# A change to a kernel

A Trainium2 kernel in Tile. Each change is traced through the code before it is run; then its result is given, and at the end why.

## The inputs

From the reference program:

~~~python
D_MODEL = 1024
BATCH = 1
SEQ = 1024
DEPTH = 2
D_INNER = 2 * D_MODEL
D_MLSTM = D_INNER // 2
D_RET = D_INNER - D_MLSTM
N_HEADS_MLSTM = 4
N_HEADS_RET = 4
HD_M = D_MLSTM // N_HEADS_MLSTM
HD_R = D_RET // N_HEADS_RET
CONV_K = 4
CHUNK = 64
EPS = 1e-6
ROPE_BASE = 10000.0
D_IN_PROJ = 5 * D_MLSTM + 2 * N_HEADS_MLSTM + 4 * D_RET
kernel_name = 'hybrid_mlstm_retention_parallel_heads'
_drawn_inputs = setup_inputs
def setup_inputs(seed: int = 0) -> dict:
    key = jax.random.key(seed)
    ks = jax.random.split(key, 16)
    f32 = jnp.float32
    x = jax.random.normal(ks[0], (BATCH, SEQ, D_MODEL), f32)
    c = jax.random.normal(ks[1], (BATCH, D_MODEL), f32)
    offset = jax.random.randint(ks[2], (BATCH, 1), 0, 4096, dtype=jnp.int32)
    positions = offset + jnp.arange(SEQ, dtype=jnp.int32)[None, :]
    w_ada = jax.random.normal(ks[3], (DEPTH, D_MODEL, 3 * D_MODEL), f32) * (0.5 * D_MODEL ** -0.5)
    b_ada = jax.random.normal(ks[4], (DEPTH, 3 * D_MODEL), f32) * 0.02
    norm_g = 1.0 + 0.02 * jax.random.normal(ks[5], (DEPTH, D_MODEL), f32)
    w_in = jax.random.normal(ks[6], (DEPTH, D_MODEL, D_IN_PROJ), f32) * (D_MODEL ** -0.5)
    conv_w = jax.random.normal(ks[7], (DEPTH, CONV_K, 2 * D_MLSTM), f32) * (CONV_K ** -0.5)
    conv_b = jax.random.normal(ks[8], (DEPTH, 2 * D_MLSTM), f32) * 0.02
    b_igate = jax.random.normal(ks[9], (DEPTH, N_HEADS_MLSTM), f32) * 0.1
    b_fgate = (jnp.linspace(3.0, 6.0, N_HEADS_MLSTM, dtype=f32)[None, :]
               + 0.1 * jax.random.normal(ks[10], (DEPTH, N_HEADS_MLSTM), f32))
    gn_m = 1.0 + 0.02 * jax.random.normal(ks[11], (DEPTH, D_MLSTM), f32)
    gn_r = 1.0 + 0.02 * jax.random.normal(ks[12], (DEPTH, D_RET), f32)
    w_out = jax.random.normal(ks[13], (DEPTH, D_INNER, D_MODEL), f32) * (D_INNER ** -0.5)
    final_g = 1.0 + 0.02 * jax.random.normal(ks[14], (D_MODEL,), f32)
    return {'x': x, 'c': c, 'positions': positions, 'w_ada': w_ada, 'b_ada': b_ada,
            'norm_g': norm_g, 'w_in': w_in, 'conv_w': conv_w, 'conv_b': conv_b,
            'b_igate': b_igate, 'b_fgate': b_fgate, 'gn_m': gn_m, 'gn_r': gn_r,
            'w_out': w_out, 'final_g': final_g}
def setup_inputs(seed=0):
    import zlib
    import numpy as np
    out = dict(_drawn_inputs(seed))
    spreads = {}
    factors = {'norm_g': 6.316,
     'conv_b': 64.0,
     'b_igate': 200.0,
     'gn_m': 22.254,
     'gn_r': 8.0,
     'final_g': 24.489}
    for name, (base, spread) in spreads.items():
        noise = np.random.default_rng([zlib.crc32(name.encode()), seed]).standard_normal(out[name].shape)
        drawn = base * np.exp(spread * noise) if base else spread * noise
        out[name] = __import__('jax').numpy.asarray(drawn.astype(out[name].dtype))
    for name, factor in factors.items():
        out[name] = (out[name] * factor).astype(out[name].dtype)
    return out
~~~

## The kernel

This version passes the check below. Parts that the changes do not touch are left out, as marked.

~~~python
import math
from contextlib import ExitStack
import numpy as np
import concourse.bass as bass
import concourse.tile as tile
from concourse import mybir
from concourse.masks import make_identity
from concourse._compat import with_exitstack
F32 = mybir.dt.float32
F32R = mybir.dt.float32r
I32 = mybir.dt.int32
AF = mybir.ActivationFunctionType
# ... lines 13 to 15 left out
P = 128
D = 1024
T = 1024
DEPTH = 2
HD = 256
NH = 4
KT = D // P
HALF = 512
CH = 256
NCH = T // CH
EPS = 1e-6
OFF_MQ, OFF_MK, OFF_MV, OFF_MO, OFF_MZ, OFF_I = 0, 1024, 2048, 3072, 4096, 5120
OFF_RQ, OFF_RK, OFF_RV, OFF_RZ = 5128, 6152, 7176, 8200
MAG_Q = 1.5 * 2.0 ** 17
MAG_I = 1.5 * 2.0 ** 23
BIG = 1e30
GAMMA = [1.0 - 2.0 ** (-5.0 - h) for h in range(NH)]
# ... lines 33 to 42 left out
        for tt in range(2):
# ... lines 44 to 55 left out
def tile_hybrid_trunk(ctx, tc, x, c, positions, w_ada, b_ada, norm_g, w_in, conv_w, conv_b,
                      b_igate, b_fgate, gn_m, gn_r, w_out, final_g, consts, out):
    nc = tc.nc
    V, A, G, PE, Q = nc.vector, nc.scalar, nc.gpsimd, nc.tensor, nc.sync
    x = x[0]
    out = out[0]
    cst = ctx.enter_context(tc.tile_pool(name="cst", bufs=1))
    big = ctx.enter_context(tc.tile_pool(name="big", bufs=60))
    wrk = ctx.enter_context(tc.tile_pool(name="wrk", bufs=2))
    dpool = ctx.enter_context(tc.tile_pool(name="dram", bufs=1, space=DRAM))
    pp = ctx.enter_context(tc.tile_pool(name="pp", bufs=2, space=PSUM))
    pa = ctx.enter_context(tc.tile_pool(name="pa", bufs=4, space=PSUM))
    uid = [0]
# ... lines 69 to 71 left out
    def bt(dt=F32, n=512):
        return big.tile([P, n], dt, tag="b", name=nm("b"))
    def wt(tag, n, bufs, dt=F32):
        return wrk.tile([P, n], dt, tag=tag, bufs=bufs, name=nm(tag))
    def ps_a():
        return pa.tile([P, 512], F32, tag="a", name=nm("pa"))
    def ps_p():
# ... lines 79 to 84 stand in the diff
        PE.matmul(o, lt[1], rt[0], start=False, stop=stop)
    ident = cst.tile([P, P], F32, tag="ident", name="ident")
    make_identity(nc, ident)
    ones = cst.tile([P, P], F32, tag="ones", name="ones")
    V.memset(ones, 1.0)
    mhalf = cst.tile([P, 4], F32, tag="mhalf", name="mhalf")
# ... lines 91 to 98 left out
    ydr = [[[dpool.tile([2, P, HALF], F32, name=f"ydr{l}_{h}_{i}") for i in range(2)] for h in range(8)]
           for l in range(DEPTH)]
    mdr = [dpool.tile([NH, T], F32, name=f"mdr{l}") for l in range(DEPTH)]
    cols, gsh = [], []
    def load_cols(l):
# ... lines 104 to 110 left out
        pt = ps_a()
# ... lines 112 to 120 left out
    for l in range(DEPTH):
        cols.append(load_cols(l))
        gsh.append(cst.tile([P, 2, KT], F32, tag=f"gsh{l}", name=f"gsh{l}"))
# ... lines 124 to 127 left out
    pt = ps_a()
    PE.transpose(pt[:, 0:8], crow[0:8, :], ident[0:8, 0:8])
    cact = cst.tile([P, KT], F32, tag="cact", name="cact")
    cth = cst.tile([P, KT], F32, tag="cth", name="cth")
    A.activation(cth, pt[:, 0:8], AF.Tanh, scale=0.5)
    V.scalar_tensor_tensor(cact, cth, 1.0, pt[:, 0:8], ALU.add, ALU.mult)
    V.tensor_scalar(cact, cact, 0.5, None, ALU.mult)
    def finish_gsh(l, k, psh, psc):
        cl = cols[l][0]
        V.tensor_tensor(gsh[l][:, 1, k:k + 1], psh, cl[:, 104 + k:105 + k], ALU.add)
# ... lines 138 to 155 stand in the diff
        for k in range(KT):
            raw = wt("raw", 512, 3)
            Q.dma_start(raw, w_ada[l, k * P:(k + 1) * P, c0:c0 + 512])
            if k == 0:
                V.tensor_scalar(acc, raw, cact[:, 0:1], None, ALU.mult)
# ... lines 161 to 209 stand in the diff
        for p in range(KT // kk):
            raw = wt("raw", 512, 3)
            Q.dma_start(raw.rearrange("p (a b) -> p a b", a=kk),
                        src[p * kk * P:(p + 1) * kk * P, c0:c0 + n].rearrange("(a p) b -> p a b", p=P))
            wH, wL = wt("wH", 512, 5, F32R), wt("wL", 512, 5, F32R)
            A.copy(wH, raw)
            G.tensor_tensor(wL, raw, f(wH), ALU.subtract)
# ... lines 217 to 229 stand in the diff
        for i in range(2):
            pi = wt("acc", 512, 4, I32)
            Q.dma_start(pi, positions[0:1, i * HALF:(i + 1) * HALF].to_broadcast([P, HALF]))
            ang = wt("th", 512, 4)
            V.tensor_copy(ang, pi)
# ... lines 235 to 237 left out
            a2 = ang
# ... lines 239 to 250 left out
            for which, sh in ((1, 0.0), (0, 0.25)):
                tmp = bt()
                if sh:
                    V.tensor_scalar(turn, turn, sh, None, ALU.add)
                V.tensor_scalar(rnd, turn, MAG_I, -MAG_I, ALU.add, ALU.add)
                V.tensor_tensor(tmp, turn, rnd, ALU.subtract)
# ... lines 257 to 263 stand in the diff
        r3 = raw.rearrange("p (k g) -> p k g", k=KT)
        gH, gL = wt("wgH", KT * 36, 1, F32R), wt("wgL", KT * 36, 1, F32R)
        V.memset(f(gH), 0.0)
        V.memset(f(gL), 0.0)
        gH3 = gH.rearrange("p (k g) -> p k g", k=KT)
        gL3 = gL.rearrange("p (k g) -> p k g", k=KT)
# ... lines 270 to 307 stand in the diff
            V.tensor_tensor_scan(mx[0:4], on4[0:4], uh[0:4], prev.get("mx", 0.0), ALU.mult, ALU.max)
            Q.dma_start(mdr[l][:, half * HALF:(half + 1) * HALF], mx[0:4])
            V.tensor_copy(T4[64:68], mx[0:4])
# ... lines 311 to 316 stand in the diff
            V.tensor_copy(C4[:, half * 4:(half + 1) * 4],
                          pt.rearrange("p (t k h) -> p t k h", t=4, k=4)[:, :, :, 0:4])
        ME = wt("ME", 16, 1)
        M4 = ME.rearrange("p (h j) -> p h j", h=4)
        Q.dma_start(M4, mdr[l].rearrange("h (j c) -> h j c", c=CH)[:, :, CH - 1:CH].rearrange("h j o -> o h j")
                    .to_broadcast([P, 4, 4]))
        eul = wt("eul", 64, 1)
        eul4 = eul.rearrange("p (h t o) -> p h t o", h=4, o=2)
        V.memset(eul, 0.0)
        A.activation(eul4[:, :, :, 0], C4[:, :, 1, :].rearrange("p t h -> p h t"), AF.Exp)
        eH, eL = wt("eH", 64, 1, F32R), wt("eL", 64, 1, F32R)
# ... lines 328 to 330 left out
        em3 = em.rearrange("p (h t) -> p h t", h=4)
# ... lines 332 to 335 left out
        wi = wd[:, 0:24].rearrange("p (h j t) -> p h j t", h=4, j=3)
        we = wd[:, 24:48].rearrange("p (h j t) -> p h j t", h=4, j=3)
        dc = wd[:, 48:56].rearrange("p (h j) -> p h j", h=4)
        for h in range(NH):
            me = M4[:, h, 0:3].unsqueeze(2).to_broadcast([P, 3, 2])
            V.tensor_tensor(wi[:, h], me, C4[:, 2:8, 2, h].rearrange("p (j t) -> p j t", t=2), ALU.subtract)
# ... lines 342 to 372 stand in the diff
                j = half * 2 + jj
                for tt in range(2):
                    o = pt[:, jj * 512 + tt * HD:jj * 512 + (tt + 1) * HD]
# ... lines 376 to 381 stand in the diff
                for tt in range(2):
                    o = pt[:, jj * 512 + tt * HD:jj * 512 + (tt + 1) * HD]
                    if ml:
                        s = gt["eul4"][:, h, 2 * j + tt, 0:1]
                    else:
                        s = kc[:, C_GS + 2 * h + tt:C_GS + 2 * h + tt + 1]
                    A.activation(vH3[:, tt, 0:HD], o, AF.Copy, scale=s)
                    V.scalar_tensor_tensor(vL3[:, tt, 0:HD], o, s, f(vH3[:, tt, 0:HD]), ALU.mult, ALU.subtract)
                if ml:
                    for dst, src in ((vH3, gt["eH"]), (vL3, gt["eL"])):
# ... lines 392 to 398 stand in the diff
    def conv_silu(l, hg, which, m, pt):
        cl = cols[l][0]
        ct = which * 8 + hg * 2 + m
        for half in range(2):
            lo = half * HALF
            acc = wt("acc", 512, 4)
            A.activation(acc, pt[:, lo:lo + HALF], AF.Identity, bias=cl[:, 8 + ct:9 + ct],
                         scale=cl[:, 24 + 48 + ct:25 + 48 + ct])
            for d in range(1, 4):
                wcol = cl[:, 24 + 16 * (3 - d) + ct:25 + 16 * (3 - d) + ct]
                s = d if half == 0 else 0
                V.scalar_tensor_tensor(acc[:, s:], pt[:, lo + s - d:lo + HALF - d], wcol, acc[:, s:], ALU.mult, ALU.add)
            th = wt("th", 512, 4)
            A.activation(th, acc, AF.Tanh, scale=0.5)
# ... lines 413 to 418 stand in the diff
                continue
            if kt[j] is None:
                kH, kL = bt(F32R), bt(F32R)
                kt[j] = (kH.rearrange("p (a b) -> p a b", a=2), kL.rearrange("p (a b) -> p a b", a=2))
            pt = ps_a()
            for tt in range(2):
                PE.transpose(pt[:, tt * P:(tt + 1) * P], src[:, jj * CH + tt * P:jj * CH + (tt + 1) * P], ident)
# ... lines 426 to 432 stand in the diff
            else:
# ... lines 434 to 454 stand in the diff
            s, u = wt("acc", 512, 4), wt("acc", 512, 4)
# ... lines 456 to 462 stand in the diff
            a, b = wt("th", 512, 4), wt("th", 512, 4)
            V.tensor_tensor(a, p1[:, sl], sinT[half], ALU.mult)
            V.tensor_tensor(b, p1[:, sl], cosT[half], ALU.mult)
            V.tensor_tensor(s, s, a, ALU.subtract)
            V.tensor_tensor(u, u, b, ALU.add)
            for m, src in ((0, s), (1, u)):
                t2 = (bt(F32R), bt(F32R))
# ... lines 470 to 514 stand in the diff
                if j > 0:
                    pi = ps_a()
                    for dt in range(2):
                        qq = qT[dt][half]
                        mm3(pi[:, 0:W], (qq[0][:, ts], qq[1][:, ts]), (state[0][:, dt, 0:W], state[1][:, dt, 0:W]),
# ... lines 520 to 547 stand in the diff
                    else:
                        A.copy(nd3[:, tt, 0:W], po[:, 0:W])
# ... lines 550 to 557 stand in the diff
            for tt in range(2):
                V.bn_stats(st6[:, 6 * tt:6 * tt + 6], src[tt])
                V.bn_aggr(mv3[:, tt, :], st6[:, 6 * tt:6 * tt + 6])
            va = wt("va", 2, 2)
            rs = wt("rsd", 2, 2)
            if ml:
# ... lines 564 to 566 left out
                V.tensor_tensor(q, q, gt["em3"][:, h, 2 * j:2 * j + 2], ALU.max)
# ... lines 568 to 570 left out
                V.tensor_scalar(va, va, EPS, None, ALU.add)
                G.tensor_tensor(rs, va, mhalf[:, 0:2], ALU.pow)
                V.tensor_tensor(rs, rs, q, ALU.mult)
            else:
                V.tensor_tensor(va, mv3[:, :, 1], kc[:, C_EPS + 2 * h:C_EPS + 2 * h + 2], ALU.add)
# ... lines 576 to 585 stand in the diff
                    PE.transpose(py[:, ct * CH + tt * P:ct * CH + (tt + 1) * P], n3[:, tt, ct * P:(ct + 1) * P], ident)
            y = wt("th", 512, 4)
            for ct in range(2):
                V.scalar_tensor_tensor(y[:, ct * CH:(ct + 1) * CH], py[:, ct * CH:(ct + 1) * CH], gn_col(l, hg, ct),
# ... lines 590 to 596 stand in the diff
        else:
            banks = [ps_a() for _ in range(4)]
        for k in range(16):
            raw = wt("raw", 512, 3)
            Q.dma_start(raw, w_out[l, k * P:(k + 1) * P, cc * 512:(cc + 1) * 512])
            wH, wL = wt("wH", 512, 5, F32R), wt("wL", 512, 5, F32R)
            split_to((wH, wL), raw)
            if yT[half][k] is None:
                yr = wt("acc", 512, 4)
                Q.dma_start(yr, ydr[l][k // 2][half][k % 2])
                y2 = (bt(F32R), bt(F32R))
                split_to(y2, yr)
                yT[half][k] = y2
            yH, yL = yT[half][k]
# ... lines 611 to 616 stand in the diff
            srcx = x[row * P:(row + 1) * P] if l == 0 else xdr[row]
            Q.dma_start(xr, srcx[:, cc * 512:(cc + 1) * 512])
            tmp = wt("th", 512, 4)
            V.tensor_tensor(tmp, banks[tt], gb[cc], ALU.mult)
            V.tensor_tensor(xr, xr, tmp, ALU.add)
            if l < DEPTH - 1:
                Q.dma_start(xdr[row][:, cc * 512:(cc + 1) * 512], xr)
            A.activation(tmp, xr, AF.Square, accum_out=ss[tt][:, cc:cc + 1])
            xnew[tt][cc] = xr
    def row_rstd(ss, tag):
        s = cst.tile([P, 4], F32, tag=tag, bufs=2, name=nm("s"))
        for tt in range(4):
            V.tensor_tensor(s[:, tt:tt + 1], ss[tt][:, 0:1], ss[tt][:, 1:2], ALU.add)
        rs = cst.tile([P, 4], F32, tag=tag + "r", bufs=2, name=nm("rs"))
# ... lines 631 to 637 stand in the diff
        for tt in range(4):
            row = half * 4 + tt
            for cc in range(2):
                xr = bt()
                Q.dma_start(xr, x[row * P:(row + 1) * P, cc * 512:(cc + 1) * 512])
# ... lines 643 to 680 stand in the diff
            fg = []
            for cc in range(2):
                t = bt()
                Q.dma_start(t, final_g[cc * 512:(cc + 1) * 512].unsqueeze(0).to_broadcast([P, 512]))
                fg.append(t)
        for half in range(2):
# ... lines 687 to 702 stand in the diff
_OUTS = [((1, T, D), 'float32')]
def kernel(**inputs):
    import numpy as _np
    import concourse.bacc as _bacc
# ... lines 707 to 709 left out
    for name in _INS:
        a = _np.ascontiguousarray(inputs[name])
        arrays[f"in_{name}_dram"] = a
        args.append(nc.dram_tensor(f"in_{name}_dram", a.shape, mybir.dt.from_np(a.dtype), kind="ExternalInput").ap())
    a = shape_constants()
    arrays["in_consts_dram"] = a
    args.append(nc.dram_tensor("in_consts_dram", a.shape, mybir.dt.from_np(a.dtype), kind="ExternalInput").ap())
    for i, (shape, dtype) in enumerate(_OUTS):
        dt = mybir.dt.from_np(_np.dtype(dtype))
        args.append(nc.dram_tensor(f"out_{i}_dram", shape, dt, kind="ExternalOutput").ap())
# ... lines 720 to 724 left out
~~~

## The check

Each version is built for the chip and then run in the instruction-level simulator with its race detector on. The run must end, and the outputs must be finite and agree with the reference within bounds. A version can fail by a data race, a semaphore race, a deadlock, NaN or inf, wrong values, a read of memory that it has not written, or a refusal by the build. The simulator fills memory that was never written with NaN and refuses most reads of bytes that still belong to an earlier tile. Tile gives a tile its slot at its first write; tiles of one tag take their slots in the order in which the code first writes them, while other ready work may be reordered; a deadlock over slots is found when the kernel is built. The race detector takes semaphore waits and drains, with what follows from them, as order. Queue order serves between TensorE's matmuls and transposes, except in the row-tile case below; on another engine it does not order a compute instruction's write after an earlier compute instruction's read, whatever the distance. It also counts as data races, when nothing orders them, two engines on one PSUM bank and 32-partition quadrant, reads included; two matmuls from different row tiles of one tiling mode into one bank and quadrant; and two Pool instructions in which different Q7 cores both read or both write the same 16 partitions, the cores being counted from each operand's start partition. A wait on an engine's compute instruction covers its earlier compute instructions. Most reads of SBUF or PSUM bytes last written under another tensor's name are refused, padding included.

## Change 1, to the kernel above

~~~diff
--- before.py
+++ after.py
@@ -79,6 +79,28 @@
         return pp.tile([P, 1024], F32, tag="p", name=nm("pp"))
     def f(ap):
         return ap.bitcast(F32)
+    clock = [0]
+    pending = []
+    def launch(gen, delay=0):
+        uid[0] += 1
+        pending.append([clock[0] + delay, uid[0], gen])
+    def tick():
+        clock[0] += 1
+        while True:
+            due = [p for p in pending if p[0] <= clock[0]]
+            if not due:
+                return
+            p = min(due, key=lambda q: (q[0], q[1]))
+            try:
+                p[0] = clock[0] + next(p[2])
+            except StopIteration:
+                pending.remove(p)
+    def drain():
+        while pending:
+            tick()
+    def run_units(gen):
+        for _ in gen:
+            tick()
     def mm3(o, lt, rt, start, stop):
         PE.matmul(o, lt[0], rt[0], start=start, stop=False)
         PE.matmul(o, lt[0], rt[1], start=False, stop=False)
@@ -138,18 +160,27 @@
         t1 = wt("sm1", 1, 2)
         V.scalar_tensor_tensor(t1, psc, 1.0, cl[:, 112 + k:113 + k], ALU.add, ALU.add)
         V.tensor_tensor(gsh[l][:, 0, k:k + 1], t1, cl[:, k:k + 1], ALU.mult)
-    def ada_columns_pe(l, k):
+    def ada_columns_first(l, k):
+        acc = wt("acc", 512, 4)
+        a2 = acc[:, 0:2 * P]
+        a3 = a2.rearrange("p (w b) -> p w b", w=2)
+        for part in range(4):
+            raw = bt()
+            r4 = raw.rearrange("p (a w b) -> p a w b", a=2, w=2)
+            for which in range(2):
+                Q.dma_start(r4[:, :, which, :], w_ada[l, part * 256:(part + 1) * 256,
+                                                      which * D + k * P:which * D + (k + 1) * P]
+                            .rearrange("(a p) b -> p a b", p=P))
+            for a in range(2):
+                kk = part * 2 + a
+                rr = raw[:, a * 256:(a + 1) * 256]
+                if kk == 0:
+                    V.tensor_scalar(a2, rr, cact[:, 0:1], None, ALU.mult)
+                else:
+                    V.scalar_tensor_tensor(a2, rr, cact[:, kk:kk + 1], a2, ALU.mult, ALU.add)
         pt = ps_a()
         for which in range(2):
-            for part in range(2):
-                raw = bt()
-                r3 = raw.rearrange("p (a b) -> p a b", a=4)
-                Q.dma_start(r3, w_ada[l, part * 512:(part + 1) * 512, which * D + k * P:which * D + (k + 1) * P]
-                            .rearrange("(a p) b -> p a b", p=P))
-                for a in range(4):
-                    kk = part * 4 + a
-                    PE.matmul(pt[:, which:which + 1], r3[:, a, :], cact[:, kk:kk + 1],
-                              start=kk == 0, stop=kk == 7)
+            PE.matmul(pt[:, which:which + 1], a2[:, which * P:(which + 1) * P], ones[:, 0:1], start=True, stop=True)
         finish_gsh(l, k, pt[:, 0:1], pt[:, 1:2])
     def ada_rows(l, c0):
         acc = wt("acc", 512, 4)
@@ -161,49 +192,46 @@
             else:
                 V.scalar_tensor_tensor(acc, raw, cact[:, k:k + 1], acc, ALU.mult, ALU.add)
         return acc
-    def ada_columns_dve(l):
-        for half in range(2):
+    def ada_columns_later(l):
+        for half in range(2):
+            accs = []
+            for which in range(2):
+                accs.append(ada_rows(l, which * D + half * 512))
+                yield 6
             pt = ps_a()
             for which in range(2):
-                acc = ada_rows(l, which * D + half * 512)
                 for i in range(4):
-                    PE.matmul(pt[:, which * 4 + i:which * 4 + i + 1], acc[:, i * P:(i + 1) * P], ones[:, 0:1],
+                    PE.matmul(pt[:, which * 4 + i:which * 4 + i + 1], accs[which][:, i * P:(i + 1) * P], ones[:, 0:1],
                               start=True, stop=True)
             for i in range(4):
                 finish_gsh(l, half * 4 + i, pt[:, i:i + 1], pt[:, 4 + i:5 + i])
-    def gate_rows(l):
-        res = []
+            yield 1
+    def gate_rows(l, res):
         for half in range(2):
             acc = ada_rows(l, 2 * D + half * 512)
             brow = wt("th", 512, 4)
             Q.dma_start(brow[0:1, :], b_ada[l, 2 * D + half * 512:2 * D + (half + 1) * 512].unsqueeze(0))
+            yield 5
             pt = ps_a()
             PE.matmul(pt, ones, acc, start=True, stop=False)
             PE.matmul(pt, ones[0:1, :], brow[0:1, :], start=False, stop=True)
             g = bt()
             V.tensor_copy(g, pt)
             res.append(g)
-        return res
-    def rstd_cols(ss, n):
-        ms = wt("ms", 4, 2)
-        V.tensor_scalar(ms[:, 0:n], ss, 1.0 / D, EPS, ALU.mult, ALU.add)
-        rs = wt("rs", 4, 2)
-        G.tensor_tensor(rs[:, 0:n], ms[:, 0:n], mhalf[:, 0:n], ALU.pow)
-        return rs
-    def norm_half(l, xt, sst, hT, half):
+    def norm_scale(xt, sst):
         for tt in range(4):
             for cc in range(2):
                 V.tensor_scalar(xt[tt][cc], xt[tt][cc], sst[tt], None, ALU.mult)
-        for k in range(KT):
-            pt = ps_a()
-            for tt in range(4):
-                PE.transpose(pt[:, tt * P:(tt + 1) * P], xt[tt][k // 4][:, (k % 4) * P:(k % 4 + 1) * P], ident)
-            hf = wt("acc", 512, 4)
-            V.tensor_scalar(hf, pt, gsh[l][:, 0, k:k + 1], gsh[l][:, 1, k:k + 1], ALU.mult, ALU.add)
-            hH, hL = bt(F32R), bt(F32R)
-            A.copy(hH, hf)
-            G.tensor_tensor(hL, hf, f(hH), ALU.subtract)
-            hT[k][half] = (hH, hL)
+    def norm_tile(l, xt, hT, half, k):
+        pt = ps_a()
+        for tt in range(4):
+            PE.transpose(pt[:, tt * P:(tt + 1) * P], xt[tt][k // 4][:, (k % 4) * P:(k % 4 + 1) * P], ident)
+        hf = wt("acc", 512, 4)
+        V.tensor_scalar(hf, pt, gsh[l][:, 0, k:k + 1], gsh[l][:, 1, k:k + 1], ALU.mult, ALU.add)
+        hH, hL = bt(F32R), bt(F32R)
+        A.copy(hH, hf)
+        G.tensor_tensor(hL, hf, f(hH), ALU.subtract)
+        hT[k][half] = (hH, hL)
     def load_w(src, c0, n):
         kk = 512 // n
         res = []
@@ -217,13 +245,14 @@
             for a in range(kk):
                 res.append((wH[:, a * n:(a + 1) * n], wL[:, a * n:(a + 1) * n]))
         return res
-    def proj_block(l, c0, hT):
-        w = load_w(w_in[l], c0, P)
-        pt = ps_p()
-        for half in range(2):
-            for k in range(KT):
-                mm3(pt[:, half * HALF:(half + 1) * HALF], w[k], hT[k][half], k == 0, k == KT - 1)
-        return pt
+    def half_block(pt, w, hT, half, k0, k1):
+        for k in range(k0, k1):
+            mm3(pt[:, half * HALF:(half + 1) * HALF], w[k], hT[k][half], k == 0, k == KT - 1)
+    def proj_units(pt, w, hT):
+        for half in range(2):
+            for k0 in (0, 4):
+                half_block(pt, w, hT, half, k0, k0 + 4)
+                yield
     rdr = [[dpool.tile([P, HALF], F32, name=f"rdr{i}{j}") for i in range(2)] for j in range(2)]
     def rotary_tables():
         c1, c2, c3 = two_pi_split()
@@ -257,7 +286,7 @@
                 V.tensor_scalar(tmp, tmp, 0.49999994, -0.49999994, ALU.min, ALU.max)
                 A.activation(tmp, tmp, AF.Sin, scale=2.0 * math.pi)
                 Q.dma_start(rdr[which][i], tmp)
-    def gates(l, hT):
+    def gate_weights(l):
         raw = wt("wgr", KT * 8, 1)
         Q.dma_start(raw.rearrange("p (k g) -> p k g", k=KT),
                     w_in[l, :, OFF_I:OFF_I + 8].rearrange("(k p) g -> p k g", p=P))
@@ -270,38 +299,43 @@
         for s, d in ((4, 0), (0, 32)):
             V.tensor_copy(gH3[:, :, d:d + 4], r3[:, :, s:s + 4])
             V.tensor_tensor(gL3[:, :, d:d + 4], r3[:, :, s:s + 4], f(gH3[:, :, d:d + 4]), ALU.subtract)
+        return gH3, gL3
+    def gate_chain(l, pgs, gt):
         bg = cols[l][1]
         COL = wt("COL", 8 * 16, 1)
         C4 = COL.rearrange("p (t k h) -> p t k h", t=8, k=4)
         prev = {}
-        on4 = None
-        for half in range(2):
-            pg = ps_a()
-            for k in range(KT):
-                mm3(pg[0:36, :], (gH3[:, k, :], gL3[:, k, :]), hT[k][half], k == 0, k == KT - 1)
+        fbs, lis_, es = [], [], []
+        for half in range(2):
+            pg = pgs[half]
             fb, li, e = bt(), bt(), bt()
             A.activation(fb[0:4], pg[0:4, :], AF.Identity, bias=bg[0:4, :])
             A.activation(li[32:36], pg[32:36, :], AF.Identity, bias=bg[32:36, :])
             A.activation(e[0:4], fb[0:4], AF.Abs)
             A.activation(e[0:4], e[0:4], AF.Exp, scale=-1.0)
-            A.activation(e[0:4], e[0:4], AF.Ln, bias=ones[0:4, 0:1])
+            fbs.append(fb)
+            lis_.append(li)
+            es.append(e)
+        for half in range(2):
+            A.activation(es[half][0:4], es[half][0:4], AF.Ln, bias=ones[0:4, 0:1])
+        on4 = bt()
+        V.memset(on4[0:4], 1.0)
+        T4s = []
+        for half in range(2):
+            fb, li, e = fbs[half], lis_[half], es[half]
             lf, lfq = fb, bt()
             V.scalar_tensor_tensor(lf[0:4], fb[0:4], 0.0, e[0:4], ALU.min, ALU.subtract)
             V.tensor_scalar(lfq[0:4], lf[0:4], MAG_Q, -MAG_Q, ALU.add, ALU.add)
             V.tensor_tensor(lf[0:4], lf[0:4], lfq[0:4], ALU.subtract)
-            if on4 is None:
-                on4 = bt()
-                V.memset(on4[0:4], 1.0)
             bq, br = bt(), bt()
             V.tensor_tensor_scan(bq[0:4], on4[0:4], lfq[0:4], prev.get("bq", 0.0), ALU.mult, ALU.add)
             V.tensor_tensor_scan(br[0:4], on4[0:4], lf[0:4], prev.get("br", 0.0), ALU.mult, ALU.add)
             liq, lir = bt(), bt()
             V.tensor_scalar(liq[0:4], li[32:36], MAG_Q, -MAG_Q, ALU.add, ALU.add)
-            lis = bt()
-            V.tensor_copy(lis[0:4], li[32:36])
-            V.tensor_tensor(lir[0:4], lis[0:4], liq[0:4], ALU.subtract)
+            V.tensor_copy(lir[0:4], li[32:36])
+            V.tensor_tensor(lir[0:4], lir[0:4], liq[0:4], ALU.subtract)
             T4, uh, mx = bt(), bt(), bt()
-            V.memset(T4, 0.0)
+            G.memset(T4, 0.0)
             V.tensor_tensor(uh[0:4], liq[0:4], bq[0:4], ALU.subtract)
             V.tensor_copy(T4[0:4], uh[0:4])
             V.tensor_tensor(T4[32:36], lir[0:4], br[0:4], ALU.subtract)
@@ -311,6 +345,10 @@
             V.tensor_tensor(uh[0:4], bq[0:4], mx[0:4], ALU.add)
             V.tensor_tensor(T4[96:100], uh[0:4], br[0:4], ALU.add)
             prev = {"bq": bq[0:4, 511:512], "br": br[0:4, 511:512], "mx": mx[0:4, 511:512]}
+            T4s.append(T4)
+        yield 7
+        for half in range(2):
+            T4 = T4s[half]
             pt = ps_a()
             for i in range(4):
                 PE.transpose(pt[:, i * P:(i + 1) * P], T4[:, i * P:(i + 1) * P], ident)
@@ -342,31 +380,39 @@
             V.tensor_tensor(we[:, h], C4[:, 0:6, 0, h].rearrange("p (j t) -> p j t", t=2), me, ALU.subtract)
         V.tensor_tensor(dc, M4[:, :, 0:2], M4[:, :, 1:3], ALU.subtract)
         A.activation(wd[:, 0:56], wd[:, 0:56], AF.Exp)
-        return dict(C4=C4, eul4=eul4, eH=eH, eL=eL, em3=em3, wi=wi, we=we, dc=dc)
-    def gate_path(l, hg, hT, ml):
-        res = [[None, None], [None, None]]
-        for m in range(2):
-            off = (hg % 4) * HD + m * P
-            pz = proj_block(l, (OFF_MZ if ml else OFF_RZ) + off, hT)
-            for half in range(2):
-                sl = slice(half * HALF, (half + 1) * HALF)
-                th = wt("th", 512, 4)
-                A.activation(th, pz[:, sl], AF.Tanh, scale=0.5)
-                g = wt("g", 512, 5)
-                V.scalar_tensor_tensor(g, th, 1.0, pz[:, sl], ALU.add, ALU.mult)
-                res[m][half] = g
-            if ml:
-                po = proj_block(l, OFF_MO + off, hT)
-                for half in range(2):
-                    sl = slice(half * HALF, (half + 1) * HALF)
-                    th = wt("th", 512, 4)
-                    A.activation(th, po[:, sl], AF.Tanh, scale=0.5)
-                    V.scalar_tensor_tensor(res[m][half], th, 1.0, res[m][half], ALU.add, ALU.mult)
-        return res
-    def v_path(l, hg, hT, ml, gt):
-        h = hg % 4
+        gt.update(C4=C4, eul4=eul4, eH=eH, eL=eL, em3=em3, wi=wi, we=we, dc=dc)
+    def z_evac(pz, res, m):
+        for half in range(2):
+            sl = slice(half * HALF, (half + 1) * HALF)
+            th = wt("th", 512, 4)
+            A.activation(th, pz[:, sl], AF.Tanh, scale=0.5)
+            g = wt("g", 512, 5)
+            V.scalar_tensor_tensor(g, th, 1.0, pz[:, sl], ALU.add, ALU.mult)
+            res[m][half] = g
+    def o_evac(po, res, m):
+        for half in range(2):
+            sl = slice(half * HALF, (half + 1) * HALF)
+            th = wt("th", 512, 4)
+            A.activation(th, po[:, sl], AF.Tanh, scale=0.5)
+            V.scalar_tensor_tensor(res[m][half], th, 1.0, res[m][half], ALU.add, ALU.mult)
+    def zcol(hg, m):
+        return (OFF_MZ if hg < 4 else OFF_RZ) + (hg % 4) * HD + m * P
+    def ocol(hg, m):
+        return OFF_MO + hg * HD + m * P
+    def gate_path(l, hg, hT, res, m0=0):
+        for m in range(m0, 2):
+            w = load_w(w_in[l], zcol(hg, m), P)
+            pz = ps_p()
+            yield from proj_units(pz, w, hT)
+            z_evac(pz, res, m)
+            if hg < 4:
+                w = load_w(w_in[l], ocol(hg, m), P)
+                po = ps_p()
+                yield from proj_units(po, w, hT)
+                o_evac(po, res, m)
+    def v_path(l, hg, hT, gt, vs):
+        h, ml = hg % 4, hg < 4
         w = load_w(w_in[l], (OFF_MV if ml else OFF_RV) + h * HD, HD)
-        vs = []
         for half in range(2):
             pt = ps_p()
             for jj in range(2):
@@ -376,6 +422,8 @@
                     ts = slice(jj * CH + tt * P, jj * CH + (tt + 1) * P)
                     for k in range(KT):
                         mm3(o, (hT[k][half][0][:, ts], hT[k][half][1][:, ts]), w[k], k == 0, k == KT - 1)
+                    if tt == 0:
+                        yield
                 vH, vL = bt(F32R, 516), bt(F32R, 516)
                 vH3 = vH.rearrange("p (a b) -> p a b", a=2)
                 vL3 = vL.rearrange("p (a b) -> p a b", a=2)
@@ -392,7 +440,7 @@
                         V.tensor_copy(dst[:, :, HD:HD + 2],
                                       f(src.rearrange("p (h t o) -> p h t o", h=4, o=2)[:, h, 2 * j:2 * j + 2, :]))
                 vs.append((vH3, vL3))
-        return vs
+                yield
     def split_to(dst, src):
         A.copy(dst[0], src)
         G.tensor_tensor(dst[1], src, f(dst[0]), ALU.subtract)
@@ -413,6 +461,8 @@
             V.scalar_tensor_tensor(acc, th, 1.0, acc, ALU.add, ALU.mult)
             yield half, acc
     def k_transposes(src, m, half, kt, h, ml, gt):
+        if False:
+            yield 0
         for jj in range(2):
             j = half * 2 + jj
             if j == NCH - 1:
@@ -426,7 +476,7 @@
             p3 = pt[:, 0:CH].rearrange("p (a b) -> p a b", a=2)
             dH, dL = kt[j][0][:, :, m * P:(m + 1) * P], kt[j][1][:, :, m * P:(m + 1) * P]
             if ml:
-                kw = wt("mx", 516, 4)[:, 0:CH]
+                kw = wt("kw", 512, 1)[:, 0:CH]
                 k3 = kw.rearrange("p (a b) -> p a b", a=2)
                 V.tensor_tensor(k3, p3, gt["we"][:, h, j, :].unsqueeze(2).to_broadcast([P, 2, P]), ALU.mult)
                 split_to((dH, dL), k3)
@@ -434,21 +484,22 @@
                 gw = float(np.float32(GAMMA[h] ** CH))
                 A.activation(dH, p3, AF.Copy, scale=gw)
                 V.scalar_tensor_tensor(dL, p3, gw, f(dH), ALU.mult, ALU.subtract)
-    def qk_ml(l, hg, which, hT, gt, kt):
-        res = [[None, None], [None, None]]
+    def qk_ml(l, hg, which, hT, gt, kt, res):
         for m in range(2):
-            pt = proj_block(l, (OFF_MK if which else OFF_MQ) + hg * HD + m * P, hT)
+            w = load_w(w_in[l], (OFF_MK if which else OFF_MQ) + hg * HD + m * P, P)
+            pt = ps_p()
+            yield from proj_units(pt, w, hT)
             for half, acc in conv_silu(l, hg, which, m, pt):
                 t2 = (bt(F32R), bt(F32R))
                 split_to(t2, acc)
                 res[m][half] = t2
                 if which:
-                    k_transposes(acc, m, half, kt, hg, True, gt)
-        return res
-    def qk_ret(l, h, which, hT, kt, cosT, sinT):
+                    launch(k_transposes(acc, m, half, kt, hg, True, gt), 2 + half)
+    def qk_ret(l, h, which, hT, kt, res, cosT, sinT):
         base = (OFF_RK if which else OFF_RQ) + h * HD
-        res = [[None, None], [None, None]]
-        p0 = proj_block(l, base, hT)
+        w = load_w(w_in[l], base, P)
+        p0 = ps_p()
+        yield from proj_units(p0, w, hT)
         su = []
         for half in range(2):
             sl = slice(half * HALF, (half + 1) * HALF)
@@ -456,7 +507,9 @@
             V.tensor_tensor(s, p0[:, sl], cosT[half], ALU.mult)
             V.tensor_tensor(u, p0[:, sl], sinT[half], ALU.mult)
             su.append((s, u))
-        p1 = proj_block(l, base + P, hT)
+        w = load_w(w_in[l], base + P, P)
+        p1 = ps_p()
+        yield from proj_units(p1, w, hT)
         for half in range(2):
             sl = slice(half * HALF, (half + 1) * HALF)
             s, u = su[half]
@@ -470,45 +523,63 @@
                 split_to(t2, src)
                 res[m][half] = t2
                 if which:
-                    k_transposes(src, m, half, kt, h, False, None)
-        return res
-    def attention(l, hg, ml, gt, qT, kT, kt, vs, gp):
-        h = hg % 4
+                    launch(k_transposes(src, m, half, kt, h, False, None), 2 + half)
+    def attention(l, hg, gt, qT, kT, kt, vs, gp):
+        h, ml = hg % 4, hg < 4
         W = HD + 2 if ml else HD
-        state = None
-        cf = None
-        for j in range(NCH):
+        sds = [None] * NCH
+        nrm = [None] * NCH
+        st = {"state": None, "cf": None}
+        def scores(j):
             half, jo = j // 2, (j % 2) * CH
             if ml:
-                mc = wt("mx", 516, 4)[:, 0:CH]
-                Q.dma_start(mc, mdr[l][h:h + 1, j * CH:(j + 1) * CH].to_broadcast([P, CH]))
-                dm = wt("mx", 516, 4)[:, 0:384]
-                G.affine_select(dm[:, 0:256], mc, [[1, 256]], ALU.is_ge, BIG, base=0, channel_multiplier=-1)
-                G.affine_select(dm[:, 256:384], mc[:, 128:256], [[1, 128]], ALU.is_ge, BIG, base=0, channel_multiplier=-1)
+                dm = wt("dm", 512, 2)[:, 0:384]
+                Q.dma_start(dm[:, 0:256], mdr[l][h:h + 1, j * CH:(j + 1) * CH].to_broadcast([P, CH]))
+                Q.dma_start(dm[:, 256:384], mdr[l][h:h + 1, j * CH + P:(j + 1) * CH].to_broadcast([P, P]))
+                G.affine_select(dm[:, 0:256], dm[:, 0:256], [[1, 256]], ALU.is_ge, BIG, base=0, channel_multiplier=-1)
+                G.affine_select(dm[:, 256:384], dm[:, 256:384], [[1, 128]], ALU.is_ge, BIG, base=0, channel_multiplier=-1)
                 for tt, sl in ((0, slice(0, 256)), (1, slice(256, 384))):
                     A.activation(dm[:, sl], dm[:, sl], AF.Exp, scale=-1.0, bias=gt["C4"][:, 2 * j + tt, 0, h:h + 1])
                 dmat = dm
             else:
                 dmat = rmask
             ps = ps_a()
-            for st, sl, t0 in ((0, slice(0, 256), 0), (1, slice(256, 384), P)):
+            for si, sl, t0 in ((0, slice(0, 256), 0), (1, slice(256, 384), P)):
                 for dt in range(2):
                     kk, qq = kT[dt][half], qT[dt][half]
-                    ks = slice(jo + st * P, jo + (st + 1) * P)
+                    ks = slice(jo + si * P, jo + (si + 1) * P)
                     qs = slice(jo + t0, jo + CH)
                     mm3(ps[:, sl], (kk[0][:, ks], kk[1][:, ks]), (qq[0][:, qs], qq[1][:, qs]), dt == 0, dt == 1)
             sd = wt("th", 512, 4)[:, 0:384]
             V.tensor_tensor(sd, ps[:, 0:384], dmat, ALU.mult)
             sH, sL = wt("sH", 384, 2, F32R), wt("sL", 384, 2, F32R)
             split_to((sH, sL), sd)
-            if j < NCH - 1:
+            sds[j] = (sH, sL)
+        def update(j):
+            if j == 0:
+                st["cf"] = wt("cf", 516, 1).rearrange("p (a b) -> p a b", a=2)
+            cf = st["cf"]
+            cH, cL = wt("cH", 516, 1, F32R), wt("cL", 516, 1, F32R)
+            new = (cH.rearrange("p (a b) -> p a b", a=2), cL.rearrange("p (a b) -> p a b", a=2))
+            for dt in range(2):
+                pu = ps_a()
+                for tt in range(2):
+                    kk = kt[j]
+                    mm3(pu[:, 0:W], (kk[0][:, tt, dt * P:(dt + 1) * P], kk[1][:, tt, dt * P:(dt + 1) * P]),
+                        (vs[j][0][:, tt, 0:W], vs[j][1][:, tt, 0:W]), tt == 0, tt == 1)
                 if j == 0:
-                    cf = wt("cf", 516, 1).rearrange("p (a b) -> p a b", a=2)
-                cH, cL = wt("cH", 516, 1, F32R), wt("cL", 516, 1, F32R)
-                new = (cH.rearrange("p (a b) -> p a b", a=2), cL.rearrange("p (a b) -> p a b", a=2))
-            nd = wt("mx", 516, 4) if ml else None
-            nd3 = nd.rearrange("p (a b) -> p a b", a=2) if ml else None
-            pin = []
+                    A.copy(cf[:, dt, 0:W], pu[:, 0:W])
+                else:
+                    dec = gt["dc"][:, h, j - 1:j] if ml else float(np.float32(GAMMA[h] ** CH))
+                    V.scalar_tensor_tensor(cf[:, dt, 0:W], cf[:, dt, 0:W], dec, pu[:, 0:W], ALU.mult, ALU.add)
+            split_to((new[0][:, :, 0:W], new[1][:, :, 0:W]), cf[:, :, 0:W])
+            st["state"] = new
+        def values(j):
+            half, jo = j // 2, (j % 2) * CH
+            state = st["state"]
+            sH, sL = sds[j]
+            nd3 = wt("nd", 516, 1).rearrange("p (a b) -> p a b", a=2) if ml else None
+            src = []
             for tt in range(2):
                 ts = slice(jo + tt * P, jo + (tt + 1) * P)
                 pi = None
@@ -520,28 +591,12 @@
                             dt == 0, ml and dt == 1)
                     if ml:
                         A.activation(nd3[:, tt, 0:W], pi[:, 0:W], AF.Copy, scale=gt["wi"][:, h, j - 1, tt:tt + 1])
-                pin.append(pi)
-            if j < NCH - 1:
-                for dt in range(2):
-                    pu = ps_a()
-                    for tt in range(2):
-                        kk = kt[j]
-                        mm3(pu[:, 0:W], (kk[0][:, tt, dt * P:(dt + 1) * P], kk[1][:, tt, dt * P:(dt + 1) * P]),
-                            (vs[j][0][:, tt, 0:W], vs[j][1][:, tt, 0:W]), tt == 0, tt == 1)
-                    if j == 0:
-                        A.copy(cf[:, dt, 0:W], pu[:, 0:W])
-                    else:
-                        dec = gt["dc"][:, h, j - 1:j] if ml else float(np.float32(GAMMA[h] ** CH))
-                        V.scalar_tensor_tensor(cf[:, dt, 0:W], cf[:, dt, 0:W], dec, pu[:, 0:W], ALU.mult, ALU.add)
-                split_to((new[0][:, :, 0:W], new[1][:, :, 0:W]), cf[:, :, 0:W])
-            src = []
-            for tt in range(2):
                 acc = not ml and j > 0
-                po = pin[tt] if acc else ps_a()
-                for st in range(tt + 1):
-                    so = (tt * P if st == 0 else 256)
+                po = pi if acc else ps_a()
+                for si in range(tt + 1):
+                    so = (tt * P if si == 0 else 256)
                     mm3(po[:, 0:W], (sH[:, so:so + P], sL[:, so:so + P]),
-                        (vs[j][0][:, st, 0:W], vs[j][1][:, st, 0:W]), st == 0 and not acc, st == tt)
+                        (vs[j][0][:, si, 0:W], vs[j][1][:, si, 0:W]), si == 0 and not acc, si == tt)
                 if ml:
                     if j > 0:
                         V.tensor_tensor(nd3[:, tt, 0:W], po[:, 0:W], nd3[:, tt, 0:W], ALU.add)
@@ -550,8 +605,6 @@
                     src.append(nd3[:, tt, 0:HD])
                 else:
                     src.append(po[:, 0:HD])
-            if j < NCH - 1:
-                state = new
             st6 = wt("st6", 12, 2)
             mv = wt("mv", 4, 2)
             mv3 = mv.rearrange("p (a b) -> p a b", a=2)
@@ -576,10 +629,13 @@
                 G.tensor_tensor(rs, va, mhalf[:, 0:2], ALU.pow)
             nmu = wt("nmu", 2, 2)
             V.scalar_tensor_tensor(nmu, mv3[:, :, 0], -1.0, rs, ALU.mult, ALU.mult)
-            n = wt("n", 512, 1)
-            n3 = n.rearrange("p (a b) -> p a b", a=2)
+            n3 = wt("n", 512, 1).rearrange("p (a b) -> p a b", a=2)
             for tt in range(2):
                 A.activation(n3[:, tt, :], src[tt], AF.Identity, scale=rs[:, tt:tt + 1], bias=nmu[:, tt:tt + 1])
+            nrm[j] = n3
+        def finish(j):
+            half, jo = j // 2, (j % 2) * CH
+            n3 = nrm[j]
             py = ps_a()
             for ct in range(2):
                 for tt in range(2):
@@ -590,7 +646,23 @@
                                        gp[ct][half][:, jo:jo + CH], ALU.mult, ALU.mult)
             Q.dma_start(ydr[l][hg][half][:, :, jo:jo + CH].rearrange("c p t -> p c t"),
                         y.rearrange("p (c t) -> p c t", c=2))
-    def out_group(l, half, cc, yT, gb, xnew, ss):
+        scores(0)
+        yield 1
+        scores(1)
+        yield 1
+        for j in range(NCH):
+            values(j)
+            yield 1
+            if j < NCH - 1:
+                update(j)
+                yield 1
+            else:
+                yield 1
+            if j + 2 < NCH:
+                scores(j + 2)
+            finish(j)
+            yield 1
+    def out_units(l, half, cc, yT, gb, xnew, ss):
         if cc == 0:
             t2 = [ps_p(), ps_p()]
             banks = [t2[i // 2][:, (i % 2) * 512:(i % 2 + 1) * 512] for i in range(4)]
@@ -611,6 +683,7 @@
             for tt in range(4):
                 ts = slice(tt * P, (tt + 1) * P)
                 mm3(banks[tt], (yH[:, ts], yL[:, ts]), (wH, wL), k == 0, k == 15)
+            yield
         for tt in range(4):
             row = half * 4 + tt
             xr = bt()
@@ -631,7 +704,23 @@
         V.tensor_scalar(s, s, 1.0 / D, EPS, ALU.mult, ALU.add)
         G.tensor_tensor(rs, s, mhalf, ALU.pow)
         return [rs[:, tt:tt + 1] for tt in range(4)]
+    def norm_later(l, xt, ss, hT, half):
+        sst = row_rstd(ss, "nrm")
+        norm_scale(xt, sst)
+        yield 4
+        for k in range(KT):
+            norm_tile(l, xt, hT, half, k)
+            yield 1
+    def final_rows(xn, ss, half, fg):
+        sst = row_rstd(ss, "nrm")
+        for tt in range(4):
+            row = half * 4 + tt
+            for cc in range(2):
+                V.scalar_tensor_tensor(xn[tt][cc], xn[tt][cc], sst[tt], fg[cc], ALU.mult, ALU.mult)
+                Q.dma_start(out[row * P:(row + 1) * P, cc * 512:(cc + 1) * 512], xn[tt][cc])
+    manual = ctx.enter_context(tc.manual_schedule(engines={mybir.EngineType.PE}))
     hT = [[None, None] for _ in range(KT)]
+    xts = []
     for half in range(2):
         xt = [[None, None] for _ in range(4)]
         ss = [cst.tile([P, 2], F32, tag="ss", bufs=8, name=nm("ss")) for _ in range(4)]
@@ -643,38 +732,66 @@
                 tmp = wt("th", 512, 4)
                 A.activation(tmp, xr, AF.Square, accum_out=ss[tt][:, cc:cc + 1])
                 xt[tt][cc] = xr
-        sst = row_rstd(ss, "nrm")
-        if half == 0:
+        norm_scale(xt, row_rstd(ss, "nrm"))
+        xts.append(xt)
+    for l in range(DEPTH):
+        gt = {}
+        gp = [[None, None], [None, None]]
+        gw = gate_weights(l)
+        wz, wo = load_w(w_in[l], zcol(0, 0), P), load_w(w_in[l], ocol(0, 0), P)
+        pgs = [ps_a(), ps_a()]
+        pz, po = ps_p(), ps_p()
+        def first(half, k):
+            mm3(pgs[half][0:36, :], (gw[0][:, k, :], gw[1][:, k, :]), hT[k][half], k == 0, k == KT - 1)
+            half_block(pz, wz, hT, half, k, k + 1)
+            half_block(po, wo, hT, half, k, k + 1)
+        if l == 0:
             for k in range(KT):
-                ada_columns_pe(0, k)
-        norm_half(0, xt, sst, hT, half)
-    for l in range(DEPTH):
-        gt = gates(l, hT)
+                ada_columns_first(0, k)
+                for half in range(2):
+                    norm_tile(0, xts[half], hT, half, k)
+                for half in range(2):
+                    first(half, k)
+                tick()
+        else:
+            for half in range(2):
+                for k in range(KT):
+                    first(half, k)
+                    tick()
+                if half == 0:
+                    drain()
+        launch(gate_chain(l, pgs, gt))
+        z_evac(pz, gp, 0)
+        o_evac(po, gp, 0)
         if l == 0:
             rotary_tables()
+        gb = []
         for hg in range(8):
             ml = hg < 4
-            h = hg % 4
             if hg == 4:
                 rot = [[], []]
                 for which in range(2):
                     for i in range(2):
-                        t = wt("mx", 516, 4)[:, 0:HALF]
+                        t = (wt("dm", 512, 2) if which == 0 else wt("nd", 516, 1) if i == 0 else wt("kw", 512, 1))[:, 0:HALF]
                         Q.dma_start(t, rdr[which][i])
                         rot[which].append(t)
-            gp = gate_path(l, hg, hT, ml)
-            vs = v_path(l, hg, hT, ml, gt)
+            if hg > 0:
+                gp = [[None, None], [None, None]]
+            run_units(gate_path(l, hg, hT, gp, 1 if hg == 0 else 0))
+            vs = []
+            run_units(v_path(l, hg, hT, gt, vs))
             kt = [None] * NCH
-            if ml:
-                kT = qk_ml(l, h, 1, hT, gt, kt)
-                qT = qk_ml(l, h, 0, hT, gt, None)
-            else:
-                kT = qk_ret(l, h, 1, hT, kt, *rot)
-                qT = qk_ret(l, h, 0, hT, None, *rot)
-            attention(l, hg, ml, gt, qT, kT, kt, vs, gp)
-            if hg == 4 and l + 1 < DEPTH:
-                ada_columns_dve(l + 1)
-        gb = gate_rows(l)
+            kT = [[None, None], [None, None]]
+            qT = [[None, None], [None, None]]
+            for which, res in ((1, kT), (0, qT)):
+                if ml:
+                    run_units(qk_ml(l, hg, which, hT, gt, kt, res))
+                else:
+                    run_units(qk_ret(l, hg % 4, which, hT, kt, res, *rot))
+            launch(attention(l, hg, gt, qT, kT, kt, vs, gp))
+            if hg == 1 and l + 1 < DEPTH:
+                launch(ada_columns_later(l + 1))
+        launch(gate_rows(l, gb))
         yT = [[None] * 16, [None] * 16]
         nhT = [[None, None] for _ in range(KT)]
         if l == DEPTH - 1:
@@ -687,16 +804,11 @@
             xn = [[None, None] for _ in range(4)]
             ss = [cst.tile([P, 2], F32, tag="ss", bufs=8, name=nm("ss")) for _ in range(4)]
             for cc in range(2):
-                out_group(l, half, cc, yT, gb, xn, ss)
-            sst = row_rstd(ss, "nrm")
+                run_units(out_units(l, half, cc, yT, gb, xn, ss))
             if l < DEPTH - 1:
-                norm_half(l + 1, xn, sst, nhT, half)
+                launch(norm_later(l + 1, xn, ss, nhT, half))
             else:
-                for tt in range(4):
-                    row = half * 4 + tt
-                    for cc in range(2):
-                        V.scalar_tensor_tensor(xn[tt][cc], xn[tt][cc], sst[tt], fg[cc], ALU.mult, ALU.mult)
-                        Q.dma_start(out[row * P:(row + 1) * P, cc * 512:(cc + 1) * 512], xn[tt][cc])
+                final_rows(xn, ss, half, fg)
         hT = nhT
 _INS = ['x', 'c', 'positions', 'w_ada', 'b_ada', 'norm_g', 'w_in', 'conv_w', 'conv_b', 'b_igate', 'b_fgate',
         'gn_m', 'gn_r', 'w_out', 'final_g']
~~~

### Trace

1. Hunks in order.
 - Host-side scheduler `launch`/`tick`/`drain`/`run_units`; it emits no instruction itself.
 - `ada_columns_first`: tags `b`, `acc`, one `ps_a`. `ada_columns_later` and `gate_rows` become generators. The norm is split into `norm_scale` and `norm_tile`.
 - `half_block`, `proj_units`: one `pp` tile, four yields.
 - `gate_weights`, `gate_chain`: `pgs` passed in, T4 cleared on Pool, `gt` filled late.
 - `z_evac`, `o_evac`, `gate_path`, `v_path`: tags `th`, `g`, `b`.
 - `k_transposes` is launched late; its `mx` scratch becomes `kw` (1 slot).
 - `attention` splits into scores/update/values/finish; `mx` becomes `dm` (2 slots) and `nd` (1 slot).
 - `out_units`, `norm_later`, `final_rows`; `manual_schedule` for PE.
 - Main loop: rotary tables move from four `mx` tiles into `dm`, `dm`, `nd`, `kw`; attention is launched instead of called.

2. Space. Old `mx` took 4 × 516 × 4 = 8256 bytes. The new tags take dm 2 × 2048 = 4096, nd 2064 and kw 2048, in all 8208. `b` stays at 60 slots. PSUM stays at pp 2 × 2 banks plus pa 4 × 1 = 8 banks. No growth; this closes.

3. Start of layer 0. `pgs` takes two `pa` slots, `pz` and `po` both `pp` slots. `ada_columns_first` and `norm_tile` use `ps_a` one at a time out of the remaining two. `wz` and `wo` take two wH slots each, 4 of 5. Is a partial group cleared by another? `pgs`, `pz` and `po` sit in different tiles; the halves of a `pp` tile are 512 fp32 each, one bank. The Trainium skill's PSUM page gives the zero region as one bank × the quadrants written, so interleaving them over k is safe. In `ada_columns_first` each column is a single closed matmul. Closed.

4. Its arithmetic: `r4` is laid out (a, w, b), so `rr = raw[:, a*256:(a+1)*256]` holds both `which` blocks of row block kk = part*2 + a. `a2` sums over kk, and the matmul with `ones[:, 0:1]` sums the partitions: the same dot product as before. `a3` is unused. Closed.

5. `gate_chain` on hg 0. First part at tick 1, `yield 7`, second part at tick 8. `gate_path` with m0=1 gives 8 ticks for z and o. `v_path` first reads `gt["eul4"]` after tick 10. `gt` is filled by then. On the copy `V.tensor_copy(lir[0:4], li[32:36])` and the in-place subtract: both operands then start at partition 0. Closed.

6. Attention ticks after a launch: 1 scores(0); 2 scores(1); 3 values(0); 4 update(0); 5 scores(2), finish(0); 6 values(1); 7 update(1); 8 scores(3), finish(1); 9 values(2); 10 update(2); 11 finish(2); 12 values(3); 14 finish(3). `sH` has 2 slots, and scores(j+2) follows values(j). `n` has 1 slot, and finish(j) precedes values(j+1). Update(j) follows the values(j) that reads the old state. Closed.

7. Does `g` with 5 slots block? Four old tiles plus one new fill it. The second new tile, from the z_evac after tick 4, needs finish(1) at tick 8. PE meanwhile runs the next block in the other `pp` slot, so it reaches finish(1). For m=1 of an mLSTM head, z_evac falls after tick 12, and finish(3) comes at tick 14 during the o block. For a retention head, z m=1 ends after tick 8 and holds a `pp` slot until tick 14; v half 0 uses the other slot, evacuated at tick 12, and half 1 can take that one from the free pool. Closed.

8. `b` tiles: hT 32, kT 8, kt 6, vs 8, qT 8 = 62 against 60. The last qT pair (m 1, half 1) must wait. Is it needed too early? Scores(0), scores(1), values(0) and update(0) use half 0; after update(0), vs[0] and kt[0] free 4 tiles. Scores(2) is at tick 5. The conv reads PSUM into `acc`, so the `pp` slot is not pinned by that wait. Closed.

9. Output phase. `out_units` cc=1 holds all four `pa` slots for 16 ticks. Attention(7) ends by tick 14 of cc=0, gate_rows by tick 11, and norm_later of half 0 by tick 12 of half 1's cc=0. `gb[0]` and `gb[1]` exist after 16 ticks. `ydr[l][7][0]` is written by tick 8 and read at k=14, after 14 ticks. Closed.

10. Layer 1 start: norm_later for half 1 is pending, and `if half == 0: drain()` finishes it before `first(1, k)` reads hT[k][1]. Closed.

11. Transition from hg 3 to hg 4. The hg 3 trip ends with `launch(attention(l, hg, gt, qT, kT, kt, vs, gp))`. `launch` only appends to `pending`; the generator body has not run. The hg 4 trip then starts with `if hg == 4:` and, before any `tick()`, writes `t = (wt("dm", 512, 2) if which == 0 else wt("nd", 516, 1) if i == 0 else wt("kw", 512, 1))[:, 0:HALF]` by `Q.dma_start(t, rdr[which][i])`. There is no `drain()` between them.

12. Who owns the slots? `rot[0]` takes both `dm` slots, `rot[1][0]` the single `nd` slot, `rot[1][1]` the single `kw` slot. Their readers are `V.tensor_tensor(s, p0[:, sl], cosT[half], ALU.mult)` and its companions in `qk_ret`, called with `*rot` for hg 4, 5, 6 and 7. The slots free only after the q block of hg 7.

13. Does attention(3) need one of these tags? In it `ml = hg < 4` is true. At tick 1 of hg 4, scores(0) executes `dm = wt("dm", 512, 2)[:, 0:384]` and `Q.dma_start(dm[:, 0:256], ...)`. This is the third `dm` tile after the two rot tiles in code order, since tiles of one tag are first written in code order. It cannot take a slot ahead of them, so it waits for hg 7's reads. `kw` is no problem: the last k_transposes of hg 3 ran within the 8 ticks of its q phase.

14. Can the wait end? `V.tensor_tensor(sd, ps[:, 0:384], dmat, ALU.mult)` needs that `dm`, and sH/sL follow from sd. Values(0), at tick 3 of hg 4, has PE matmuls that read sH/sL. PE is under `manual_schedule`, so it keeps code order, and those matmuls stand before the projections of hg 4's qk, and so before hg 7's. Hence dm(attention 3) → rot readers of hg 7 → PE projections of hg 7 → values(0) of attention 3 → sH → dm(attention 3). The cycle is closed. `nd` gives a second cycle: values(0) writes `nd3` by `A.copy`, needing the slot held by `rot[1][0]`.

15. Would another placement avoid it? The earlier `mx` had four slots, but attention was called in full before the rot tiles were written. Here the rot writes are first in code, and neither tag has a spare slot. No schedule of the other engines changes it.

16. Weighing. Space, g, pp, b, PSUM groups and the ydr order close. The slot cycle at hg 4 of layer 0 is certain on every schedule and would be met at build time, before any simulation could show a race or a value error. The forecast is a deadlock over `dm` (and `nd`), found by the build.

Verdict before the run: it deadlocks (chance of passing: 4 in 100).

### Result

The version deadlocked.

~~~text
DeadlockException: Deadlock detected!
Tile dm_1124_5975 (needed by I-5976, InstDMACopy from kernel.py::537) is waiting for a slot of tag 'dm' of pool 'wrk' (bufs=2); all of that tag's slots are held by dm_1113_5942, dm_1114_5944.
Tile wH_1201_6369 (needed by I-6371, InstTensorCopy from kernel.py::243) is waiting for a slot of tag 'wH' of pool 'wrk' (bufs=5); all of that tag's slots are held by wH_1121_5958, wH_1154_6138, wH_1157_6144, wH_1195_6357, wH_1198_6363.
Tile raw_1251_6745 (needed by I-6746, InstDMACopy from kernel.py::240) is waiting for a slot of tag 'raw' of pool 'wrk' (bufs=3); all of that tag's slots are held by raw_1200_6367, raw_1203_6373, raw_1248_6739.
If the tiles on a line above must be live at the same time, raise bufs= for their tag or give some of them another tag.
  line 832, in kernel: with tile.TileContext(nc) as tc:
~~~

## Trying a fix

Steps 11 to 14 found it: dm_1113_5942 and dm_1114_5944 are the two rot[0] tiles, dm_1124_5975 is the attention(3) tile filled at line 537, and the wH and raw lines are its backlog. The rot writes must follow attention(3).

~~~diff
--- before.py
+++ after.py
@@ -769,4 +769,9 @@
         for hg in range(8):
             ml = hg < 4
+            if hg > 0:
+                gp = [[None, None], [None, None]]
+            run_units(gate_path(l, hg, hT, gp, 1 if hg == 0 else 0))
+            vs = []
+            run_units(v_path(l, hg, hT, gt, vs))
             if hg == 4:
                 rot = [[], []]
@@ -776,9 +781,4 @@
                         Q.dma_start(t, rdr[which][i])
                         rot[which].append(t)
-            if hg > 0:
-                gp = [[None, None], [None, None]]
-            run_units(gate_path(l, hg, hT, gp, 1 if hg == 0 else 0))
-            vs = []
-            run_units(v_path(l, hg, hT, gt, vs))
             kt = [None] * NCH
             kT = [[None, None], [None, None]]
~~~

At hg 4, gate_path ticks 8 times and v_path 8 times. Attention(3) last writes dm at tick 8 and nd at tick 12, and ends at tick 14, so all its tiles precede the rot writes, which still precede qk_ret. No space is added. The remaining risk is a second fault that this one hid: slots of b, g or pp in the retention heads, or a race in the simulator. Chance of passing: 77 in 100.

The patched version passed the check.

The pass confirms that writing the rotary tiles after `v_path` ends the wait, and no other fault showed; the patched version was not run on a chip. The patch cures the fault: no launch or tick moves, so attention still overlaps the projections. It gives up only the earlier place of the table loads. It rests on the 16 ticks before the rotary writes covering tick 12, where attention(3) writes its last `nd` tile, and no line enforces that. The rotary writes need only follow the last `dm` and `nd` tiles of attention(3), not all of it, and a tag of their own, if the space allows, would break the same cycle.

## Why change 1 failed

The check's own terms decide this case: tiles of one tag are first written in code order, and a tile waits while its tag's slots are held. Under `manual_schedule` PE keeps code order too, so no reordering breaks such a cycle. Before the change, `attention` ran in full inside its own trip, so its `mx` tiles were all written before the rotary tiles took the four slots.

On a chip. The build stops while the instructions are being ordered, so no program exists and nothing reaches a chip.

The trace in hindsight. The forecast was right. Steps 11 to 14 decided it. The message confirms the `dm` wait. Step 5 is false in "first reads `gt["eul4"]` after tick 10": `v_path` yields once after `tt == 0`, so the first read follows tick 9. `gt` is filled at tick 8, so its conclusion stands. The second cycle, over `nd`, is not in the message; the patched version lacks it, since its rotary tiles are written after `values(3)` of hg 3. That version keeps the `g`, `b` and `pp` counts of steps 7 and 8, so its pass settles those doubts for the build and the simulator.

To carry over. When a direct call becomes a deferred generator, list the tags its body still has to write. Then check that the tiles of those tags that are first written between the launch and the last tick of the body leave it a slot, or free one without waiting on work that stands behind the body. An engine held to code order puts more work behind it.
